# A change to a kernel

A Trainium2 kernel in Tile. Each change is traced through the code before it is run; then its result is given, and at the end why.

## The inputs

From the reference program:

~~~python
D_MODEL = 1024
BATCH = 1
SEQ = 512
DEPTH = 1
DEC_BATCH = 8
DEC_SEQ = 1
PAST_LEN = 1024
PAGE_SIZE = 128
ATT_GROUPS = ((128, 1), (512, 4), (2048, 16))
N_GROUPS = 3
ATT_HEADS = 8
ATT_HEAD_DIM = 64
ATT_WIDTH = N_GROUPS * ATT_HEADS * ATT_HEAD_DIM
ATT_OUT = ATT_HEADS * ATT_HEAD_DIM
HG_HEADS = 8
HG_DK = 128
HG_DV = D_MODEL // HG_HEADS
HG_CHUNK = 64
PEER_HEADS = 8
PEER_KEYS = 128
PEER_EXPERTS = PEER_KEYS * PEER_KEYS
PEER_TOPK = 16
PEER_QDIM = 256
PEER_HALF = PEER_QDIM // 2
PEER_BLOCK = 256
EPS = 1e-6
IN_SPLITS = (ATT_WIDTH, ATT_WIDTH, ATT_WIDTH, HG_HEADS * HG_DK, HG_HEADS * HG_DK, HG_HEADS * HG_DV, HG_HEADS * HG_DV, D_MODEL, D_MODEL)
IN_WIDTH = sum(IN_SPLITS)
IN_OFFSETS = tuple(int(o) for o in np.cumsum(IN_SPLITS)[:-1])
kernel_name = 'hybrid_dilswa_hgrn2_peer_step'
_drawn_inputs = setup_inputs
def setup_inputs(seed: int = 0) -> dict:
    key = jax.random.key(seed)
    ks = iter(jax.random.split(key, 32))
    def nrm(shape, scale=1.0):
        return jax.random.normal(next(ks), shape, jnp.float32) * scale
    def gain(shape):
        return 1.0 + 0.02 * jax.random.normal(next(ks), shape, jnp.float32)
    kv_tail = (2, ATT_HEADS, ATT_HEAD_DIM)
    return {
        'x_prompt': nrm((BATCH, SEQ, D_MODEL)),
        'x_sample': nrm((DEC_BATCH, DEC_SEQ, D_MODEL)),
        'cache_kv_w128': nrm((DEPTH, DEC_BATCH, min(ATT_GROUPS[0][0], PAST_LEN)) + kv_tail),
        'cache_kv_w512': nrm((DEPTH, DEC_BATCH, min(ATT_GROUPS[1][0], PAST_LEN)) + kv_tail),
        'cache_kv_w2048': nrm((DEPTH, DEC_BATCH, min(ATT_GROUPS[2][0], PAST_LEN)) + kv_tail),
        'state_hgrn': nrm((DEPTH, DEC_BATCH, HG_HEADS, HG_DK, HG_DV), 0.5),
        'c_prompt': nrm((BATCH, D_MODEL)),
        'c_sample': nrm((DEC_BATCH, D_MODEL)),
        'w_ada': nrm((DEPTH, D_MODEL, 6 * D_MODEL), 0.5 * D_MODEL ** -0.5),
        'b_ada': nrm((DEPTH, 6 * D_MODEL), 0.02),
        'norm1_w': gain((DEPTH, D_MODEL)),
        'norm2_w': gain((DEPTH, D_MODEL)),
        'w_in': nrm((DEPTH, D_MODEL, IN_WIDTH), D_MODEL ** -0.5),
        'q_norm_w': gain((DEPTH, ATT_HEAD_DIM)),
        'k_norm_w': gain((DEPTH, ATT_HEAD_DIM)),
        'hg_lb_logits': nrm((DEPTH + 1, HG_HEADS * HG_DK)),
        'hg_norm_w': gain((DEPTH, HG_DV)),
        'w_br_a': nrm((DEPTH, ATT_OUT, D_MODEL), ATT_OUT ** -0.5),
        'w_br_b': nrm((DEPTH, HG_HEADS * HG_DV, D_MODEL), (HG_HEADS * HG_DV) ** -0.5),
        'w_o': nrm((DEPTH, D_MODEL, D_MODEL), D_MODEL ** -0.5),
        'w_peer_q': nrm((DEPTH, D_MODEL, PEER_HEADS * PEER_QDIM), D_MODEL ** -0.5),
        'peer_subkeys': nrm((DEPTH, 2, PEER_KEYS, PEER_HALF), PEER_HALF ** -0.5),
        'peer_u': nrm((DEPTH, PEER_EXPERTS, D_MODEL), D_MODEL ** -0.5),
        'peer_v': nrm((DEPTH, PEER_EXPERTS, D_MODEL), PEER_HEADS ** -0.5),
    }
def setup_inputs(seed=0):
    import zlib
    import numpy as np
    out = dict(_drawn_inputs(seed))
    spreads = {}
    factors = {'cache_kv_w128': 5.661,
     'cache_kv_w512': 5.106,
     'cache_kv_w2048': 7.142,
     'norm1_w': 2.874,
     'norm2_w': 18.774,
     'q_norm_w': 8.0,
     'k_norm_w': 4.185,
     'hg_norm_w': 8.0}
    for name, (base, spread) in spreads.items():
        noise = np.random.default_rng([zlib.crc32(name.encode()), seed]).standard_normal(out[name].shape)
        drawn = base * np.exp(spread * noise) if base else spread * noise
        out[name] = __import__('jax').numpy.asarray(drawn.astype(out[name].dtype))
    for name, factor in factors.items():
        out[name] = (out[name] * factor).astype(out[name].dtype)
    return out
~~~

## The kernel

This version passes the check below. Parts that the changes do not touch are left out, as marked.

~~~python
from contextlib import ExitStack
from functools import partial
import numpy as np
import concourse.bass as bass
import concourse.tile as tile
from concourse import mybir
from concourse.masks import make_identity
from concourse._compat import with_exitstack
F32 = mybir.dt.float32
F32R = mybir.dt.float32r
BF16 = mybir.dt.bfloat16
I32 = mybir.dt.int32
U32 = mybir.dt.uint32
U8 = mybir.dt.uint8
AF = mybir.ActivationFunctionType
ALU = mybir.AluOpType
AX = mybir.AxisListType
PSUM = bass.MemoryType.PSUM
DRAM = bass.MemoryType.DRAM
P = 128
D = 1024
KC = D // P
NT = 512
NS = 8
N = NT + NS
NH = N // 2
EPS = 1e-6
NEG = -1.0e30
LEVELS = (64, 32, 16, 8, 4, 2, 1)
NSP = 52
UAHEAD = 2
MO = (2,) * 8 + (0,) * 8
MH = (0,) * 8
NB = 3 * P
NCAND = 4 * 16 + 12 * 4
GI = 4
SPANS = ((0, 0, 64, 256), (0, 32, 96, 320), (64, 64, 128, 416), (64, 96, 128, 480))
RAW = 4
LAG = 4
PLAIN = (0, 1)
GT = ((0,),(1,),(2,),(3,),(),(4,),(5,),(6,))
GL = (7,)
HD = (1, 3, 5, 7)
QKV = 12
QB = 1
NB_ = dict(sq=1, rs=2, shi=2, slo=2)
GU = (0, 1, 2, 4, 5, 6, 8, 9, 10, 12, 13, 14)
def shape_constants():
    j = np.arange(P)
    t = np.arange(NT)
    m0 = np.full((P, 4, NT), NEG, np.float32)
    for r in range(4):
        d = (r + 4 * j)[:, None] - t[None, :]
        m0[:, r][(d >= 0) & (d <= 128)] = 0.0
    d = j[:, None] - j[None, :]
    m12 = np.full((P, 2, P), NEG, np.float32)
    m12[:, 0][d >= 0] = 0.0
    m12[:, 1][(d >= 0) & (d % 4 == 0)] = 0.0
    lv = np.zeros((P, len(LEVELS) + 2, 64), np.float32)
    s = j[:, None]
    for i, L in enumerate(LEVELS):
        q = j[j // L % 2 == 1][None, :]
        lv[:, i] = (s // (2 * L) == q // (2 * L)) & (s // L % 2 == 0)
    lv[:, -2:] = (s == j[None, :]).reshape(P, 2, 64)
    reset = np.ones((P, NT), np.float32)
    reset[:, ::P] = 0.0
    iota = np.broadcast_to(np.arange(P, dtype=np.float32), (P, P)).copy()
    bd = np.zeros((P, P), np.float32)
    bd[:64, :64] = bd[64:, 64:] = 1.0 / 64
    return {"m0": m0.reshape(P, -1), "m12": m12.reshape(P, -1), "lv": lv.reshape(P, -1),
            "reset": reset, "iota": iota, "bd": bd}
@with_exitstack
def layer(ctx, tc, A, O, K):
    nc = tc.nc
    act, dve, pool, pe, dma, dma2 = nc.scalar, nc.vector, nc.gpsimd, nc.tensor, nc.sync, nc.sync
    cp = ctx.enter_context(tc.tile_pool(name="cp", bufs=1))
    dr = ctx.enter_context(tc.tile_pool(name="dr", bufs=1, space=DRAM))
    ident = cp.tile([P, P], F32, name="ident")
    make_identity(nc, ident)
    eps = cp.tile([P, 1], F32, name="eps")
    pool.memset(eps, EPS)
    ones_d = cp.tile([P, P], F32, name="ones_d")
    pool.memset(ones_d, 1.0 / D)
    iota = cp.tile([P, P], F32, name="iota")
    cols = cp.tile([P, 84], F32, name="cols")
    modsT = cp.tile([P, 48, 10], F32, name="modsT")
    cT = cp.tile([P, KC, 10], F32, name="cT")
    c20 = cp.tile([P, KC, 20], F32R, name="c20")
    a1 = cp.tile([P, KC, 9], F32, name="a1")
    a2 = cp.tile([P, KC, 9], F32, name="a2")
    lb = cp.tile([P, 8], F32, name="lb")
    oml = cp.tile([P, 8], F32, name="oml")
    wq8 = cp.tile([P, 1], F32, name="wq8")
    d_x = dr.tile([4, P, D], F32, name="d_x")
    d_xs = dr.tile([NS, D], F32, name="d_xs")
    d_g2 = dr.tile([10, D], F32, name="d_g2")
    d_s = dr.tile([KC, 2, P, N], F32, name="d_s")
    d_q = dr.tile([NS, 3, 512], F32, name="d_q")
    d_kv = dr.tile([NS, 3, 2, 512], F32, name="d_kv")
    d_hv = dr.tile([8, NS, P], F32, name="d_hv")
    d_h2 = dr.tile([NS, D], F32, name="d_h2")
    d_si = dr.tile([NS, 8, 16], I32, name="d_si")
    d_sg = dr.tile([NS, 8, 16], F32, name="d_sg")
    d_ge = dr.tile([NSP, P, NB], F32, name="d_ge")
    d_G = dr.tile([NB // 32, P, P * 32], F32, name="d_G")
    def col(i):
        return cols[:, i:i + 1]
    C_B, C_N1, C_N2, C_L0, C_L1, C_Q, C_K, C_HG = 0, 48, 56, 64, 72, 80, 81, 82
    def split(hi, lo, src, eng=None, first=None):
        if first:
            first.tensor_copy(hi, src)
        else:
            act.activation(hi, src, AF.Copy)
        return (eng or dve).tensor_tensor(out=lo, in0=src, in1=hi.bitcast(F32), op=ALU.subtract)
    psums = ExitStack()
    pP = psums.enter_context(tc.tile_pool(name="pP", bufs=2, space=PSUM))
    banks = [psums.enter_context(tc.tile_pool(name="pA", bufs=4, space=PSUM))]
    wp = ctx.enter_context(tc.tile_pool(name="wp", bufs=3, side="right"))
    yb = ctx.enter_context(tc.tile_pool(name="yb", bufs=1, side="right"))
    mix = ExitStack()
    xp = mix.enter_context(tc.tile_pool(name="xp", bufs=1, side="right"))
    hs_ = ExitStack()
    fp = hs_.enter_context(tc.tile_pool(name="fp", bufs=1))
    def bank(name="pa"):
        return banks[-1].tile([P, 512], F32, tag="pa", name=name)
    def pair_bank():
        return pP.tile([P, 2, 512], F32, tag="pp", name="pp")
    def half(ps):
        return ps[:, :, :NH]
    def two(t):
        return t.rearrange("p (s n) -> p s n", s=2)
    def yblk(name):
        return yb.tile([P, N], F32, tag="yb", name=name, bufs=6)
    def wtile(tag, dt, bufs=3, pl=None):
        return (pl or wp).tile([P, KC * P], dt, tag=tag, name=tag, bufs=bufs)
    def wload(src, kc, width, eng=None, first=None, pl=None, bufs=(RAW, 3)):
        raw = wtile("raw", F32, bufs[0], pl)
        r = raw[:, :kc * width].rearrange("p (k c) -> p k c", k=kc)
        dma.dma_start(r, src)
        hi, lo = wtile("whi", F32R, bufs[1], pl), wtile("wlo", F32R, bufs[1], pl)
        n = kc * width
        split(hi[:, :n], lo[:, :n], raw[:, :n], eng, first)
        return [x[:, :n].rearrange("p (k c) -> p k c", k=kc) for x in (hi, lo)]
    def proj(src, kc, xhi, xlo, eng=None, w=None):
        whi, wlo = w or wload(src, kc, P, eng)
        ps = pair_bank()
        for k in range(kc):
            first, last = k == 0, k == kc - 1
            for w, x, n in ((whi, xhi, 0), (whi, xlo, 1), (wlo, xhi, 2)):
                for s in range(2):
                    pe.matmul(ps[:, s, :NH], w[:, k, :], x[:, k, s * NH:(s + 1) * NH],
                              start=first and n == 0, stop=last and n == 2)
        return ps
    def mods(slabs, pl=None, between=None):
        def columns(s, pb):
            n = 10 if pl and 1 in PLAIN else 20
            ps, pt = pb[:, :256], pb[:, 256:]
            mrow = yblk("mrow")[:n, :256]
            act.activation(mrow, ps[0:n, :256], AF.Copy)
            for i in range(2):
                pe.transpose(out=pt[:, i * n:i * n + n], in_=mrow[:, i * P:(i + 1) * P], identity=ident[:n, :n])
            p3 = pt[:, :2 * n].rearrange("p (i n) -> p i n", i=2)
            m3 = modsT[:, 2 * s:2 * s + 2]
            dve.tensor_tensor(out=m3, in0=p3[:, :, 0:10], in1=cols[:, 2 * s:2 * s + 2, None].to_broadcast([P, 2, 10]), op=ALU.add)
            if n == 20:
                dve.tensor_tensor(out=m3, in0=p3[:, :, 10:20], in1=m3, op=ALU.add)
            return s
        last = None
        for s in slabs:
            pb = bank("pm") if pl else pair_bank()[:, 0]
            for k2 in (1, 0):
                src = A["w_ada"][s, k2]
                if pl and k2 in PLAIN:
                    raw = wtile("raw", F32, 6, pl).rearrange("p (k c) -> p k c", k=4)
                    dma.dma_start(raw, src)
                    for k in range(4):
                        pe.matmul(pb[0:10, :256], cT[:, k2 * 4 + k, :], raw[:, k, :], start=k2 == 1 and k == 0,
                                  stop=k2 == 0 and k == 3)
                    continue
                whi, wlo = wload(src, 4, 256, pool if k2 and not pl else None, None, pl, (6 if pl else RAW, 3))
                for k in range(4):
                    kk = k2 * 4 + k
                    pe.matmul(pb[0:20, :256], c20[:, kk, :], whi[:, k, :], start=k2 == 1 and k == 0, stop=False)
                    pe.matmul(pb[0:10, :256], c20[:, kk, 0:10], wlo[:, k, :], start=False, stop=k2 == 0 and k == 3)
            if between and last:
                between()
                between = None
            if last:
                yield columns(*last)
            last = s, pb
        yield columns(*last)
    def gain(a, sc0, w0, c0=0, n=KC):
        dve.scalar_tensor_tensor(out=a[:, c0:c0 + n], in0=modsT[:, sc0 + c0:sc0 + c0 + n, 0:9], scalar=1.0,
                                 in1=cols[:, w0 + c0:w0 + c0 + n, None].to_broadcast([P, n, 9]),
                                 op0=ALU.add, op1=ALU.mult)
    def modulate_samples(hs, a, sh0, hi, lo):
        dve.tensor_mul(hs, hs, a[:, :, 1:9])
        dve.tensor_add(hs, hs, modsT[:, sh0:sh0 + 8, 1:9])
        split(hi[:, :, NT:], lo[:, :, NT:], hs)
    def modulate_chunk(c, t, x, rs, a, sh0, hi, lo, eng):
        dve.scalar_tensor_tensor(out=t, in0=x, scalar=a[:, c, 0:1], in1=rs[:, :NT], op0=ALU.mult, op1=ALU.mult)
        dve.tensor_scalar(t, t, modsT[:, sh0 + c, 0:1], None, op0=ALU.add)
        split(hi[:, c, :NT], lo[:, c, :NT], t, eng)
    hT_hi = fp.tile([P, KC, N], F32R, name="hT_hi")
    hT_lo = fp.tile([P, KC, N], F32R, name="hT_lo")
    with tc.tile_pool(name="st", bufs=1) as st:
        dma.dma_start(cT, A["cT"])
        sg = st.tile([P, KC, 10], F32, name="sg")
        act.activation(sg, cT, AF.Sigmoid)
        dve.tensor_mul(cT, cT, sg)
        act.activation(c20[:, :, 0:10], cT, AF.Copy)
        dve.tensor_tensor(out=c20[:, :, 10:20], in0=cT, in1=c20[:, :, 0:10].bitcast(F32), op=ALU.subtract)
        xT = st.tile([P, KC, N], F32, name="xT")
        hs = st.tile([P, KC, NS], F32, name="hs")
        rs = st.tile([P, N], F32, name="rs")
        def small():
            dma.dma_start(cols[:, :83], A["cols"])
            nc.scalar.dma_start(iota, K["iota"])
            dve.tensor_scalar(wq8, col(C_Q), 0.125, None, op0=ALU.mult)
        def norms():
            for c in range(KC):
                dma.dma_start(xT[:, c], A["xT"][:, c])
            pr = [bank("pr") for _ in range(2)]
            for c in range(KC):
                sq = st.tile([P, N], F32, tag="sq", name="sq", bufs=2)
                act.activation(sq, xT[:, c], AF.Square)
                for s in range(2):
                    pe.matmul(pr[s][:, :NH], ones_d, sq[:, s * NH:(s + 1) * NH], start=c == 0, stop=c == KC - 1)
            for s in range(2):
                act.activation(rs[:, s * NH:(s + 1) * NH], pr[s][:, :NH], AF.Sqrt, bias=eps)
# ... lines 231 to 240 left out
    att = xp.tile([P, 4, N], F32, name="att")
    ph_ = ExitStack()
    hb = ph_.enter_context(tc.tile_pool(name="hb", bufs=1))
    def hblk(name):
        return hb.tile([P, N], F32, tag="hb", name=name, bufs=12)
    def wcol(c0):
        return A["w_in"][c0 // P]
# ... lines 248 to 254 left out
        def finish():
            for s in range(2):
                ps = bank("pn")
                for i, t in enumerate(parts):
                    pe.matmul(ps[:, :NH], lhsT, t[:, s * NH:(s + 1) * NH], start=i == 0, stop=i == len(parts) - 1)
                act.activation(rs[:, s * NH:(s + 1) * NH], ps[:, :NH], AF.Sqrt, bias=eps)
            dve.reciprocal(rs, rs)
            dve.scalar_tensor_tensor(out=x, in0=x, scalar=w, in1=rs, op0=ALU.mult, op1=ALU.mult)
        return finish
    def r4(t):
        return t[:, :NT].rearrange("p (j r) -> p r j", r=4)
    mx = hb.tile([P, 8], F32, name="mx", bufs=1)
    e0 = hb.tile([P, 8], F32, name="e0", bufs=1)
    e1 = hb.tile([P, 8], F32, name="e1", bufs=1)
# ... lines 269 to 277 left out
    with tc.tile_pool(name="at", bufs=2) as at:
        m0 = at.tile([P, 4, NT], BF16, name="m0", bufs=1)
        m12 = at.tile([P, 256], F32, name="m12", bufs=1)
        bd_ = at.tile([P, P], F32, name="bd_", bufs=1)
        bd = at.tile([P, P], F32R, name="bd", bufs=1)
# ... lines 283 to 288 left out
        for hp in range(4):
            q, k, v, vtm = {}, {}, {}, {}
            for g in range(3):
                for t, dst, w in ((0, q, wq8), (1, k, col(C_K)), (2, v, None)):
                    ps = proj(wcol(t * 1536 + g * 512 + hp * P), KC, hT_hi, hT_lo)
                    x = at.tile([P, N], F32, tag="qkv", name="x", bufs=QKV)
# ... lines 295 to 297 left out
                    if w is not None:
                        finish = norm_bc(x, bd, w, lambda n, dt: at.tile([P, N], dt, tag=n, name=n, bufs=NB_[n]))
                    dst[g] = x
                vt = at.tile([P, 4, P], F32, tag=f"vt{g}", name="vt", bufs=1)
# ... lines 302 to 312 left out
                qt = at.tile([NS, 3, P], F32, tag="qt", name="qt", bufs=2)
# ... lines 314 to 316 left out
            qs_, ks_ = ([at.tile([P, NT], F32R, tag=f"{n}{hh}", name=n, bufs=QB) for hh in range(2)] for n in ("qs", "ks"))
            k_lo = at.tile([P, NT], F32R, tag="k_lo", name="k_lo", bufs=QB)
# ... lines 319 to 325 left out
            for r in range(4):
                po = bank("po")
                for hh in range(2):
# ... lines 329 to 335 left out
                    sm = at.tile([P, 768], F32, tag="sm", name="sm")
                    st4 = at.tile([P, 4], F32, tag="st4", name="st4", bufs=4)
# ... lines 338 to 343 left out
                    rl = at.tile([P, 1], F32, tag="rl", name="rl", bufs=4)
                    dve.reciprocal(rl, st4[:, 3:4])
                    dve.tensor_scalar(sm, sm, rl, None, op0=ALU.mult)
                    pt = at.tile([P, 544], F32, tag="pt", name="pt")
# ... lines 348 to 362 left out
    def decode_attention(da, hp_):
        caches = (A["cache_kv_w128"], A["cache_kv_w512"], A["cache_kv_w2048"])
        dil, nrow = (1, 4, 16), (128, 128, 67)
        def taps(b, i, g, name):
            t = da.tile([P, 512], F32, tag="tap", name=name, bufs=4)
            n = 128 if g < 2 else 64
            src = caches[g][0, b, :, i].rearrange("(t d) h e -> t d (h e)", d=dil[g])[:, 0]
            dma2.dma_start(t[:n], src)
            if g == 2:
                dma2.dma_start(t[64:67], d_kv[b, :, i])
            return t
        sc = da.tile([P, 3, 64], F32, name="sc", bufs=1)
        for b in range(NS):
            for g in range(3):
                kt = taps(b, 0, g, "kt")
                n = nrow[g]
                qb = da.tile([P, 512], F32, tag="qb", name="qb", bufs=2)
# ... lines 380 to 383 left out
                pr = da.tile([P, 512], F32, tag="pr", name="pr", bufs=1)
# ... lines 385 to 391 left out
        pr = da.tile([64, 323], F32, name="pr2", bufs=1)
        s4 = da.tile([64, 4], F32, name="s4", bufs=1)
# ... lines 394 to 402 left out
        pw = da.tile([P, 3, 64], F32, name="pw", bufs=1)
# ... lines 404 to 406 left out
        one_v = da.tile([P, 1], F32, name="one_v", bufs=1)
# ... lines 408 to 419 left out
    hg = mix.enter_context(tc.tile_pool(name="hgo", bufs=1, side="right")).tile([P, KC, N], F32, name="hg")
    with tc.tile_pool(name="da", bufs=2) as da, tc.tile_pool(name="hgp", bufs=2) as hp_:
        lv = hp_.tile([P, 9 * 64], U8, name="lv", bufs=1)
        reset = hp_.tile([P, NT], BF16, name="reset", bufs=1)
        ones_v = hp_.tile([P, P], F32, name="ones_v", bufs=1)
        pool.memset(ones_v, 1.0 / P)
        pool.dma_start(reset, K["reset"])
        def t2(name, bufs=None):
            return hp_.tile([P, N], F32, tag="t2", name=name, bufs=14)[:, :NT]
        w = hp_.tile([P, 9 * 64], F32, name="w", bufs=1)
        dma2.dma_start(w, K["lv"])
        dve.tensor_copy(lv, w)
        def t128(t):
            return t[:, :NT].rearrange("p (a c) -> p a c", c=P)
        def gates(c):
            for i in range(2):
                ps = proj(wcol(8704 + i * D + c * P), KC, hT_hi, hT_lo)
                y = yblk("y")
                act.activation(two(y), half(ps), AF.Sigmoid)
                dma2.dma_start(d_s[c, i], y)
        for h in range(8):
            if h == 4:
                decode_attention(da, hp_)
            def hcol(i):
                return wcol(4608 + i * D + h * P)
# ... lines 445 to 481 left out
            vs = hp_.tile([NS, P], F32, tag="vs", name="vs")
# ... lines 483 to 525 left out
            for a in range(4):
# ... lines 527 to 532 left out
                new = hp_.tile([P, P], F32, tag="state", name="state", bufs=2)
# ... lines 534 to 540 left out
            ss = hp_.tile([P, NS, P], F32, tag="ss", name="ss", bufs=1)
            dma2.dma_start(ss, A["state_hgrn"][h])
            vb = hp_.tile([P, NS, P], F32, tag="vb", name="vb", bufs=1)
# ... lines 544 to 551 left out
            ob = hp_.tile([P, N], F32, tag="t2", name="ob", bufs=14)
            act.activation(ob[:, :NT], po, AF.Copy)
            dve.tensor_copy(ob[:, NT:], pos[:, :NS])
            norm_bc(ob, ones_v, col(C_HG), lambda n, dt: hp_.tile([P, N], dt, tag="t2", name=n, bufs=14))()
# ... lines 556 to 564 left out
    xp2 = hs_.enter_context(tc.tile_pool(name="xp2", bufs=1))
    yp = mix.enter_context(tc.tile_pool(name="yp", bufs=1, side="right"))
    a_hi = xp2.tile([P, 4, N], F32R, name="a_hi")
    a_lo = xp2.tile([P, 4, N], F32R, name="a_lo")
    g_hi = xp2.tile([P, KC, N], F32R, name="g_hi")
    g_lo = xp2.tile([P, KC, N], F32R, name="g_lo")
    y_hi = yp.tile([P, KC, N], F32R, name="y_hi")
    y_lo = yp.tile([P, KC, N], F32R, name="y_lo")
# ... lines 573 to 589 left out
    lp2 = ctx.enter_context(tc.tile_pool(name="lp2", bufs=1))
    h_hi = lp2.tile([P, KC, N], F32R, name="h_hi")
    h_lo = lp2.tile([P, KC, N], F32R, name="h_lo")
    h3 = lp2.tile([P, D], F32, name="h3")
    accs = lp2.tile([NS, D], F32, name="accs")
    sel3 = lp2.tile([P, 3, 8, 16], F32, name="sel3")
    idx3 = lp2.tile([P, P], I32, name="idx3")
    one = lp2.tile([P, 1], F32, name="one")
    pool.memset(one, 1.0)
    idx_s = lp2.tile([P, 8], I32, name="idx_s")
    g_s = lp2.tile([P, 8], F32, name="g_s")
    d_s8 = lp2.tile([P, 8], F32, name="d_s8")
    by16 = lp2.tile([P, NS], F32, name="by16")
    dve.tensor_reduce(out=by16, in_=ident.rearrange("p (b j) -> p b j", j=16), op=ALU.add, axis=AX.X)
    d3 = lp2.tile([P, P], F32, name="d3")
    tks = ExitStack()
    tk = tks.enter_context(tc.tile_pool(name="tk", bufs=1))
    lps = ExitStack()
    lp = lps.enter_context(tc.tile_pool(name="lp", bufs=1))
    xT = lp.tile([P, KC, N], F32, name="x1T")
    skT = tk.tile([P, 2, P], F32, name="skT")
    dma2.dma_start(skT, A["skT"])
    pr = [bank("pr") for _ in range(2)]
    def squares(c):
        sq = yblk("sq")
        act.activation(sq, xT[:, c], AF.Square)
        for s in range(2):
            pe.matmul(pr[s][:, :NH], ones_d, sq[:, s * NH:(s + 1) * NH], start=c == 0, stop=c == KC - 1)
    for c in range(KC):
# ... lines 619 to 624 left out
        xc = lp.tile([P, N], F32, tag="xc", name="xc", bufs=3)
# ... lines 626 to 635 left out
    sp = ctx.enter_context(tc.tile_pool(name="sp", bufs=1, side="right"))
    acc3 = sp.tile([P, D], F32, name="acc3")
# ... lines 638 to 644 left out
    def wq_load(i):
        raws[i] = wtile("raw", F32, RAW)
        dma.dma_start(raws[i].rearrange("p (k c) -> p k c", k=KC), A["w_peer_q"][i])
    def wq_split(i):
        hi, lo = wtile("whi", F32R), wtile("wlo", F32R)
        split(hi, lo, raws.pop(i), pool)
        wq.append([x.rearrange("p (k c) -> p k c", k=KC) for x in (hi, lo)])
    wq_load(2)
    wq_load(3)
    def rows_out(dst, src, n):
        pt = pair_bank()
        for c in range(KC):
            pe.transpose(out=pt[:n, c // 4, c % 4 * P:(c % 4 + 1) * P], in_=src(c), identity=ident)
        t = lp.tile([P, D], F32, tag="xrow", name="xrow", bufs=2)
        act.activation(t[:n].rearrange("p (s n) -> p s n", s=2), pt[:n], AF.Copy)
        dma2.dma_start(dst, t[:n])
    for t in range(2):
        rows_out(d_x[t], lambda c: xT[:, c, t * P:(t + 1) * P], P)
    hs = lp.tile([P, KC, NS], F32, name="hs")
    ht = lp.tile([P, KC, P], F32, name="ht")
# ... lines 665 to 668 left out
    def second(c, t):
        sh = modsT[:, 24 + c, 0:1]
        dve.scalar_tensor_tensor(out=h_lo[:, c, :NT], in0=t, scalar=sh, in1=h_hi[:, c, :NT].bitcast(F32), op0=ALU.add, op1=ALU.subtract)
        dve.tensor_scalar(ht[:, c], t[:, NB:NT], sh, None, op0=ALU.add)
# ... lines 673 to 689 left out
    def tile3():
        p3 = pair_bank()
        for c in range(KC):
            pe.transpose(out=p3[:, c // 4, c % 4 * P:(c % 4 + 1) * P], in_=ht[:, c], identity=ident)
        act.activation(h3.rearrange("p (s n) -> p s n", s=2), p3, AF.Copy)
        rows_out(d_h2, lambda c: hs[:, c], NS)
# ... lines 696 to 699 left out
    tk1 = tk1s.enter_context(tc.tile_pool(name="tk1", bufs=1))
    us, ut, ges = {}, {}, {}
    def load_u(i):
        t = wtile("raw", F32, RAW)
        dma.dma_start(t, A["uT"][i].rearrange("p k c -> p (k c)"))
        us[i] = t
    def split_u(i, eng):
        ur, u_hi, u_lo = us.pop(i), wtile("whi", F32R), wtile("wlo", F32R)
        split(u_hi, u_lo, ur, eng)
        ut[i] = [x.rearrange("p (k c) -> p k c", k=KC) for x in (u_hi, u_lo)]
    def dense(i):
        u_hi, u_lo = ut.pop(i)
        ph = bank("ph")
        for k in range(KC):
            for n, (w, x) in enumerate(((u_hi, h_hi), (u_hi, h_lo), (u_lo, h_hi))):
                pe.matmul(ph[:, :NB], w[:, k], x[:, k, :NB], start=k == 0 and n == 0, stop=k == KC - 1 and n == 2)
        ges[i] = ge = yblk("ge")[:, :NB]
        def gelu():
            act.activation(ge, ph[:, :NB], AF.Gelu_apprx_tanh)
            if i < NSP:
                nc.scalar.dma_start(d_ge[i], ge)
        return gelu
    done = [0, 0, 0]
    gelus = []
    def ahead(eng, wait=False):
        for k, f, n in ((2, load_u, 3), (1, lambda i: split_u(i, eng), 2)):
            while done[k] < min(NSP, done[0] + n):
                f(done[k])
                done[k] += 1
        if done[0] < NSP:
            gelus.append(dense(done[0]))
            done[0] += 1
            if not wait:
                gelus.pop(0)()
    def best16(n, x, vals, idx, size, tag, pools=None):
        y = (pools or tk1).tile([P, size], F32, tag=tag, name="y", bufs=2)
        dve.max(out=vals[:, 0:8], in_=x)
        dve.max_index(out=idx[:, 0:8], in_max=vals[:, 0:8], in_values=x)
        dve.match_replace(out=y[:n], in_to_replace=vals[:, 0:8], in_values=x, imm_value=-3.0e38)
        dve.max(out=vals[:, 8:16], in_=y[:n])
        dve.max_index(out=idx[:, 8:16], in_max=vals[:, 8:16], in_values=y[:n])
    def candidates(out, v1, v2, n, T):
        for a0, na, nb, o in ((0, 4, 16, 0), (4, 12, 4, 64)):
            dve.tensor_tensor(out=out[:, :, o:o + na * nb].rearrange("p t (a b) -> p t a b", b=nb),
                              in0=v1[:, :, a0:a0 + na, None].to_broadcast([n, T, na, nb]),
                              in1=v2[:, :, None, :nb].to_broadcast([n, T, na, nb]), op=ALU.add)
    def resolve(n, H, pos_, ix_, out, pools, bufs):
        pp = pools.tile([P, 2, H, 16], U32, tag=f"pp{H}", name="pp", bufs=bufs)
        pf = pools.tile([P, 3, H, 16], F32, tag=f"pf{H}", name="pf", bufs=bufs)
        far = pools.tile([P, H, 16], U8, tag=f"far{H}", name="far", bufs=bufs)
        dve.tensor_scalar(far[:n], pos_, 64, None, op0=ALU.is_ge)
        for p, (near, away) in enumerate(((4, 2), (15, 3))):
            op = ALU.bitwise_and if p else ALU.logical_shift_right
            e3 = pools.tile([P, H, 16, 16], BF16, tag=f"e3{H}", name="e3", bufs=bufs)
# ... lines 754 to 758 left out
            pb = pools.tile([P, H, 16], BF16, tag=f"pb{H}", name="pb", bufs=bufs)
# ... lines 760 to 767 left out
    def weights(n, H, w, pools):
        sm = pools.tile([P, 2, H], F32, tag=f"sm{H}", name="sm")
        dve.tensor_reduce(out=sm[:n, 0], in_=w, op=ALU.add, axis=AX.X)
        dve.reciprocal(sm[:n, 1], sm[:n, 0])
        dve.tensor_tensor(out=w, in0=w, in1=sm[:n, 1, :, None].to_broadcast([n, H, 16]), op=ALU.mult)
    ssel = tk1.tile([64, 3, 1, 16], F32, name="ssel")
    qs = tk1.tile([P, 2, NS, 8], F32, name="qs")
    val = tk1.tile([P, 4, 8, 2, 16], F32, name="val")
    ix = tk1.tile([P, 4, 8, 2, 16], U32, name="ix")
    sval = tk1.tile([64, 2, 16], F32, name="sval")
    six = tk1.tile([64, 2, 16], U32, name="six")
    tk2s = ExitStack()
    tk2 = tk2s.enter_context(tc.tile_pool(name="tk2", bufs=1))
    def scores(i, q):
        h, p = divmod(i, 2)
        pt = bank("pt")
        for t in range(4):
            pe.matmul(pt[:, t * P:(t + 1) * P], q[:, t * P:(t + 1) * P], skT[:, p], start=True, stop=True)
        sc = tk2.tile([P, NT], F32, tag="sc", name="sc", bufs=4)
        act.activation(sc, pt, AF.Copy)
        return h, p, sc
    def best_keys(h, p, sc):
        for t in (3, 0, 1, 2):
            best16(P, sc[:, t * P:(t + 1) * P], val[:, t, h, p], ix[:, t, h, p], P, "y1", tk2)
    before = None
    for i in range(16):
        if i + 4 < 16:
            wq_load(i + 4)
        elif i > 12:
            load_u(i - 13)
            done[2] += 1
        ps = proj(None, KC, h_hi, h_lo, None, wq.pop(0)) if i else q0
        if i < 14:
            wq_split(i + 2)
        else:
            split_u(i - 14, pool)
            done[1] += 1
        q = yblk("q")
        act.activation(two(q), half(ps), AF.Copy)
        pool.tensor_copy(qs[:, i % 2, :, i // 2], q[:, NT:])
        if before:
            best_keys(*scores(*before))
        before = i, q
    ahead(pool)
    best_keys(*scores(*before))
    pt = bank("pt")
    for p in range(2):
        pe.matmul(pt[:64, p * P:(p + 1) * P], qs[:, p].rearrange("e b h -> e (b h)"), skT[:, p], start=True, stop=True)
    sc = tk2.tile([P, NT], F32, tag="sc", name="sc", bufs=4)
    act.activation(sc[:64, :256], pt[:64, :256], AF.Copy)
    ahead(pool)
    for p in range(2):
        best16(64, sc[:64, p * P:(p + 1) * P], sval[:, p], six[:, p], P, "y1", tk2)
    tk2s.close()
    def choose(n, H, v1, v2, ix_, top, pos, out):
        cand = tk1.tile([P, H, NCAND], F32, tag=f"cand{H}", name="cand", bufs=1)[:n]
        candidates(cand, v1, v2, n, H)
        yield
        for h in range(H):
            best16(n, cand[:, h], top[:, h], pos[:, h], NCAND, "y2")
            yield
        w = out(0)
        dve.tensor_tensor(out=w, in0=top, in1=top[:, :, 0:1].to_broadcast([n, H, 16]), op=ALU.subtract)
        act.activation(w, w, AF.Exp)
        yield from resolve(n, H, pos, ix_, out, tk1, 1)
        weights(n, H, w, tk1)
        yield
    def choose_tile(t, sel):
        top = tk1.tile([P, 8, 16], F32, tag="top", name="top", bufs=1)
        pos = tk1.tile([P, 8, 16], U32, tag="pos", name="pos", bufs=1)
        yield from choose(P, 8, val[:, t, :, 0], val[:, t, :, 1], lambda p: ix[:, t, :, p], top, pos, lambda i: sel[:, i])
    steps = [0, 0]
    def gather(tab, idx):
        t = sp.tile([P, D], F32, tag="gat", name="gat", bufs=6)
        pool.indirect_dma_start(out=t, out_offset=None, in_=A[tab][0], in_offset=bass.IndirectOffsetOnAxis(ap=idx, axis=0))
        return t
    def chosen_samples():
        stop_ = tk1.tile([64, 1, 16], F32, name="stop_")
        spos = tk1.tile([64, 1, 16], U32, name="spos")
        yield from choose(64, 1, sval[:, None, 0], sval[:, None, 1], lambda p: six[:, None, p], stop_, spos, lambda i: ssel[:, i])
        sidx = tk1.tile([64, 16], I32, name="sidx")
        dve.scalar_tensor_tensor(out=sidx, in0=ssel[:, 1, 0], scalar=128.0, in1=ssel[:, 2, 0], op0=ALU.mult, op1=ALU.add)
        dma.dma_start(d_si.rearrange("b h k -> (b h) k"), sidx)
        dma.dma_start(d_sg.rearrange("b h k -> (b h) k"), ssel[:, 0, 0])
        dma.dma_start(idx_s, d_si.rearrange("b h (i k) -> (b h i) k", i=2))
        dma.dma_start(g_s, d_sg.rearrange("b h (i k) -> (b h i) k", i=2))
    pend = []
    def later(f, lag=LAG):
        pend.append(f)
        while len(pend) > lag:
            pend.pop(0)()
    def chosen(n, nb, idx, h, dots, g, acc):
        junk = sp.tile([P, D], BF16, tag="junk", name="junk", bufs=1)
        def dot(s, ug):
            dve.scalar_tensor_tensor(out=junk, in0=ug, scalar=1.0, in1=h, op0=ALU.mult, op1=ALU.mult,
                                     accum_out=dots[:, s:s + 1])
            if s % nb == nb - 1:
                sl = slice(s + 1 - nb, s + 1)
                act.activation(dots[:, sl], dots[:, sl], AF.Gelu_apprx_tanh)
                dve.tensor_mul(dots[:, sl], dots[:, sl], g[:, sl])
        def add(s, vg):
            if s == 0:
                dve.tensor_scalar(acc, vg, dots[:, 0:1], None, op0=ALU.mult)
            else:
                dve.scalar_tensor_tensor(out=acc, in0=vg, scalar=dots[:, s:s + 1], in1=acc, op0=ALU.mult, op1=ALU.add)
        for su in range(n + nb + LAG):
            sv = su - nb - LAG
            if su < n:
                later(partial(dot, su, gather("peer_u", idx[:, su:su + 1])))
            if sv >= 0:
                later(partial(add, sv, gather("peer_v", idx[:, sv:sv + 1])))
            yield
    def chain():
        yield from chosen(P, 16, idx3, h3, d3, sel3[:, 0].rearrange("p h k -> p (h k)"), acc3)
        hb = sp.tile([P, D], F32, tag="gat", name="hb", bufs=6)
        for b in range(NS):
            nc.scalar.dma_start(hb[16 * b:16 * b + 16], d_h2[b:b + 1].to_broadcast([16, D]))
        acc_s = sp.tile([P, D], F32, tag="gat", name="acc_s", bufs=6)
        yield from chosen(8, 8, idx_s, hb, d_s8, g_s, acc_s)
        def total():
            for d in range(2):
                ps = bank("psum")
                pe.matmul(ps[:NS], by16, acc_s[:, d * 512:(d + 1) * 512], start=True, stop=True)
                act.activation(accs[:, d * 512:(d + 1) * 512], ps[:NS], AF.Copy)
        later(total)
        later(lambda: None, 0)
    sparse = chain()
    n_sparse = P + 16 + LAG + 16 + LAG
    def step():
        steps[1] += 1
        return next(sparse, 0) is None
    for k, _ in enumerate(choose_tile(3, sel3)):
        if k % 3 == 0:
            ahead(pool)
    dve.scalar_tensor_tensor(out=idx3, in0=sel3[:, 1].rearrange("p h k -> p (h k)"), scalar=128.0,
                             in1=sel3[:, 2].rearrange("p h k -> p (h k)"), op0=ALU.mult, op1=ALU.add)
    gp_ = ExitStack()
    gp = gp_.enter_context(tc.tile_pool(name="gp", bufs=1))
    oas, obs, pgs, sels, stages_ = {}, {}, {}, {}, {}
    def new_sel():
        return tk1.tile([P, 3, 8, 16], F32, tag="sel", name="sel", bufs=1)
    def turn(t, sel):
        pt = bank("pt")
        for i in range(3):
            pe.transpose(out=pt[:, i * P:(i + 1) * P], in_=sel[:, i].rearrange("p h k -> p (h k)"), identity=ident)
        sels[t] = tk1.tile([P, 3, P], F32, tag="selT", name="selT", bufs=2)
        act.activation(sels[t].rearrange("p i n -> p (i n)"), pt[:, :384], AF.Copy)
    def one_hots(g):
        t, n = g // 32, g % 32 * 4
        oas[g], obs[g] = (gp.tile([P, 4, P], F32, tag=x, name=x, bufs=3) for x in ("oa", "ob"))
        for o, i in ((oas[g], 2), (obs[g], 1)):
            dve.tensor_tensor(out=o, in0=iota[:, None, :].to_broadcast([P, 4, P]),
                              in1=sels[t][:, i, n:n + 4, None].to_broadcast([P, 4, P]), op=ALU.is_equal)
    def weighed(g):
        t, n = g // 32, g % 32 * 4
        for j in range(4):
            act.activation(oas[g][:, j], oas[g][:, j], AF.Copy, scale=sels[t][:, 0, n + j:n + j + 1])
    def spread(g):
        if g % 2 == 0:
            pgs[g // 2] = pair_bank()
        oa, ob = oas.pop(g), obs.pop(g)
        for j in range(4):
            pe.matmul(pgs[g // 2][:, g % 2, j * P:(j + 1) * P], oa[:, j], ob[:, j], start=True, stop=True)
    def staged(b):
        if b % 4 == 0:
            stages_[b // 4] = gp.tile([P, P, 32], F32, tag="stage", name="stage", bufs=2)
        st = stages_[b // 4]
        n0 = b % 4 * 8
        act.activation(st[:, :, n0:n0 + 8], pgs.pop(b).rearrange("p s (n i) -> p i (s n)", i=P), AF.Copy)
        if b % 4 == 3:
            nc.scalar.dma_start(d_G[b // 4], st.rearrange("p i n -> p (i n)"))
    sel = new_sel()
    for k, _ in enumerate(choose_tile(0, sel)):
        if k % 3 == 0:
            ahead(pool)
    turn(0, sel)
    one_hots(0)
    one_hots(1)
    ahead(dve)
    weighed(0)
    for b in range(48):
        t, b_ = divmod(b, 16)
        if b_ == 0:
            sel = new_sel() if t < 2 else None
            pieces, n_pieces = (choose_tile(t + 1, sel), 16) if t < 2 else (chosen_samples(), 9)
            got = 0
        while got < n_pieces * (b_ + 1) / 14:
            got += 1
            next(pieces, None)
        if b_ == 14:
            for _ in pieces:
                pass
            if t < 2:
                turn(t + 1, sel)
        for s in range(2):
            g = 2 * b + s
            if g + 2 < 96:
                one_hots(g + 2)
            if g + 1 < 96:
                weighed(g + 1)
            spread(g)
            if s == 0 and gelus:
                gelus.pop(0)()
            if s == 0 and b:
                staged(b - 1)
        if b_ in GU:
            ahead(dve, True)
        if b % 4 == 3:
            step()
    staged(47)
    while gelus:
        gelus.pop(0)()
    gp_.close()
    tk1s.close()
    tks.close()
    vp = ctx.enter_context(tc.tile_pool(name="vp", bufs=2))
    cs, vr, vs, gts = {}, {}, {}, {}
    def load(i):
        if i < NSP:
            ges[i] = yblk("ge")[:, :NB]
            dma.dma_start(ges[i], d_ge[i])
        else:
            load_u(i)
        if i % GI == 0:
            gts[i // GI] = vp.tile([P, NB // 32, GI * 32], F32, tag=f"gt{i >= NSP}", name="gt", bufs=2)
            dma.dma_start(gts[i // GI], d_G[:, :, i * 32:(i + GI) * 32].rearrange("b p x -> p b x"))
        vr[i] = vp.tile([P, D], F32, tag="vr", name="vr", bufs=3)
        dma.dma_start(vr[i], A["peer_v"][0, i * P:(i + 1) * P])
    order = sorted(range(P), key=lambda i: (i + 0.5) / NSP if i < NSP else (i - NSP + 0.5) / (P - NSP))
    for i in order[:4]:
        load(i)
    while done[0] < NSP:
        ahead(dve)
    psums.close()
    pacc = ctx.enter_context(tc.tile_pool(name="pacc", bufs=1, space=PSUM))
    banks.append(ctx.enter_context(tc.tile_pool(name="pH", bufs=2, space=PSUM)))
    acc = [pacc.tile([P, 512], F32, name=f"acc{i}") for i in range(6)]
    def b32(t):
        return t.rearrange("p (b n) -> p b n", n=32)
    def split_v(i):
        vs[i] = [vp.tile([P, D], F32R, tag=n, name=n, bufs=3) for n in ("vhi", "vlo")]
        split(*vs[i], vr.pop(i), dve)
    def weighted(i):
        ge = ges[i]
        dve.tensor_mul(b32(ge), b32(ge), gts[i // GI][:, :, (i % GI) * 32:(i % GI + 1) * 32])
        cs[i] = [vp.tile([P, NB], F32R, tag=n, name=n, bufs=3) for n in ("chi", "clo")]
        act.activation(cs[i][0], ge, AF.Copy)
    def second_part(i):
        c_hi, c_lo = cs[i]
        dve.tensor_tensor(out=c_lo, in0=ges.pop(i), in1=c_hi.bitcast(F32), op=ALU.subtract)
    def out_block(i, first, last):
        c_hi, c_lo = cs.pop(i)
        v_hi, v_lo = vs.pop(i)
        for n, (a, b) in enumerate(((c_hi, v_hi), (c_hi, v_lo), (c_lo, v_hi))):
            for t in range(3):
                for d in range(2):
                    pe.matmul(acc[2 * t + d], a[:, t * P:(t + 1) * P], b[:, d * 512:(d + 1) * 512],
                              start=first and n == 0, stop=last and n == 2)
    pace = [2 if i < NSP else 3 for i in order]
    rows = [(k < P) + (20 <= k < 148) + (148 <= k < 156) + (160 <= k) for k in range(n_sparse)]
    before = steps[1]
    def stages(j):
        def at(k):
            return order[j + k] if 0 <= j + k < P else None
        if j >= 0 and at(4) is not None:
            load(at(4))
        if at(3) is not None and at(3) >= NSP:
            split_u(at(3), dve)
        if at(2) is not None:
            split_v(at(2))
            if at(2) >= NSP:
                dense(at(2))()
        if at(1) is not None:
            second_part(at(1))
        if at(2) is not None:
            weighted(at(2))
        while j >= 0 and steps[1] < n_sparse and sum(rows[before:steps[1]]) < sum(rows[before:]) * sum(pace[:j + 1]) / sum(pace[:-4]):
            step()
        if j >= 0:
            out_block(at(0), j == 0, j == P - 1)
    for j in range(-3, P):
        stages(j)
    while step():
        pass
    order_.__exit__(None, None, None)
    def x_rows(src, n):
        x = sp.tile([P, D], F32, tag="gat", name="x", bufs=6)
        dma.dma_start(x[:n], src)
        return x
    g2b = vp.tile([P, D], F32, tag="vr", name="g2b", bufs=3)
    dma.dma_start(g2b, d_g2[0:1].to_broadcast([P, D]))
    g2s = x_rows(d_g2[1:9], NS)
    xs = x_rows(d_xs, NS)
    dve.tensor_mul(accs, accs, g2s[:NS])
    dve.tensor_add(accs, accs, xs[:NS])
    dma.dma_start(O["y_sample"], accs)
    x = x_rows(d_x[3], P)
    dve.tensor_mul(acc3, acc3, g2b)
    dve.tensor_add(acc3, acc3, x)
    dma.dma_start(O["y_prompt"][3], acc3)
    xo = [x_rows(d_x[t], P) for t in range(3)]
    for t in range(3):
        for d in range(2):
            cols_ = slice(d * 512, (d + 1) * 512)
            y = yblk("y")[:, :512]
            dve.tensor_mul(y, acc[2 * t + d], g2b[:, cols_])
            pool.tensor_tensor(out=y, in0=y, in1=xo[t][:, cols_], op=ALU.add)
            dma.dma_start(O["y_prompt"][t][:, cols_], y)
def blocks(w, width=P):
    rows, columns = w.shape
    return w.reshape(rows // P, P, columns // width, width).transpose(2, 1, 0, 3)
def laid_out(a):
    rows = [a[n].reshape(-1, P) for n in ("b_ada", "norm1_w", "norm2_w", "hg_lb_logits")]
    rows += [np.tile(a[n].reshape(1, -1), (1, 2)) for n in ("q_norm_w", "k_norm_w")] + [a["hg_norm_w"].reshape(1, P)]
    x = np.concatenate([a["x_prompt"][0], a["x_sample"][:, 0]], axis=0)
    c = np.concatenate([a["c_prompt"], a["c_sample"], a["c_prompt"]], axis=0)
    out = {n: a[n] for n in ("cache_kv_w128", "cache_kv_w512", "cache_kv_w2048", "peer_u", "peer_v")}
    out["cols"] = np.concatenate(rows, axis=0).T
    out["xT"] = x.reshape(N, KC, P).transpose(2, 1, 0)
    out["cT"] = c.reshape(10, KC, P).transpose(2, 1, 0)
    out["state_hgrn"] = a["state_hgrn"][0].transpose(1, 2, 0, 3)
    out["skT"] = a["peer_subkeys"][0].transpose(2, 0, 1)
    out["w_ada"] = a["w_ada"][0].reshape(2, 4, P, 24, 256).transpose(3, 0, 2, 1, 4)
    for n in ("w_in", "w_br_a", "w_br_b", "w_o", "w_peer_q"):
        out[n] = blocks(a[n][0])
    out["uT"] = a["peer_u"][0].reshape(P, P, KC, P).transpose(0, 3, 2, 1)
    return {n: np.ascontiguousarray(v) for n, v in out.items()}
_OUTS = [("y_prompt", (4, P, D)), ("y_sample", (NS, D)), ("kv0", (2, 4, P, P + NS)), ("kv1", (2, 4, P, N)), ("kv2", (2, 4, P, N)),
         ("hgrn_p", (8, P, P)), ("hgrn_s", (8, P, NS, P))]
def as_returned(o):
    kv_p, kv_s = [], []
    for g in range(3):
        t = o[f"kv{g}"].transpose(3, 0, 1, 2).reshape(-1, 2, 8, 64)
        kv_p.append(t[None, None, :-NS])
        kv_s.append(t[None, -NS:, None])
    res = [o["y_prompt"].reshape(1, NT, D), o["y_sample"][:, None], *kv_p, o["hgrn_p"][None, None], *kv_s, o["hgrn_s"].transpose(2, 0, 1, 3)[None]]
    return tuple(np.ascontiguousarray(v) for v in res)
def kernel(**inputs):
    import concourse.bacc as _bacc
    from concourse.bass_utils import run_bass_kernel_spmd as _run
    nc = _bacc.Bacc("TRN2", target_bir_lowering=False, num_devices=1)
    arrays, A, O, K = {}, {}, {}, {}
    for name, a in laid_out({n: np.asarray(v) for n, v in inputs.items()}).items():
        arrays["in_" + name] = a
        A[name] = nc.dram_tensor("in_" + name, a.shape, mybir.dt.from_np(a.dtype), kind="ExternalInput").ap()
    for name, a in shape_constants().items():
        arrays["c_" + name] = a
        K[name] = nc.dram_tensor("c_" + name, a.shape, mybir.dt.from_np(a.dtype), kind="ExternalInput").ap()
    for name, shape in _OUTS:
        O[name] = nc.dram_tensor("out_" + name, shape, F32, kind="ExternalOutput").ap()
    with tile.TileContext(nc) as tc:
        layer(tc, A, O, K)
    r = _run(nc, [arrays], core_ids=[0])
    return as_returned({name: r.results[0]["out_" + name] for name, _ in _OUTS})
~~~

## The check

Each version is built for the chip and then run in the instruction-level simulator with its race detector on. The run must end, and the outputs must be finite and agree with the reference within bounds. A version can fail by a data race, a semaphore race, a deadlock, NaN or inf, wrong values, a read of memory that it has not written, or a refusal by the build. The simulator fills memory that was never written with NaN and refuses most reads of bytes that still belong to an earlier tile. Tile gives a tile its slot at its first write; tiles of one tag take their slots in the order in which the code first writes them, while other ready work may be reordered; a deadlock over slots is found when the kernel is built.

## Change 1, to the kernel above

~~~diff
--- before.py
+++ after.py
@@ -27,7 +27,7 @@
 EPS = 1e-6
 NEG = -1.0e30
 LEVELS = (64, 32, 16, 8, 4, 2, 1)
-NSP = 52
+NSP = 56
 UAHEAD = 2
 MO = (2,) * 8 + (0,) * 8
 MH = (0,) * 8
@@ -982,22 +982,25 @@
     tks.close()
     vp = ctx.enter_context(tc.tile_pool(name="vp", bufs=2))
     cs, vr, vs, gts = {}, {}, {}, {}
-    def load(i):
+    def load_products(i):
         if i < NSP:
             ges[i] = yblk("ge")[:, :NB]
             dma.dma_start(ges[i], d_ge[i])
         else:
             load_u(i)
+    def load(i):
         if i % GI == 0:
             gts[i // GI] = vp.tile([P, NB // 32, GI * 32], F32, tag=f"gt{i >= NSP}", name="gt", bufs=2)
             dma.dma_start(gts[i // GI], d_G[:, :, i * 32:(i + GI) * 32].rearrange("b p x -> p b x"))
         vr[i] = vp.tile([P, D], F32, tag="vr", name="vr", bufs=3)
         dma.dma_start(vr[i], A["peer_v"][0, i * P:(i + 1) * P])
     order = sorted(range(P), key=lambda i: (i + 0.5) / NSP if i < NSP else (i - NSP + 0.5) / (P - NSP))
-    for i in order[:4]:
+    for i in order[:3]:
         load(i)
     while done[0] < NSP:
         ahead(dve)
+    for i in order[:3]:
+        load_products(i)
     psums.close()
     pacc = ctx.enter_context(tc.tile_pool(name="pacc", bufs=1, space=PSUM))
     banks.append(ctx.enter_context(tc.tile_pool(name="pH", bufs=2, space=PSUM)))
@@ -1029,7 +1032,8 @@
     def stages(j):
         def at(k):
             return order[j + k] if 0 <= j + k < P else None
-        if j >= 0 and at(4) is not None:
+        if j >= -1 and at(4) is not None:
+            load_products(at(4))
             load(at(4))
         if at(3) is not None and at(3) >= NSP:
             split_u(at(3), dve)
~~~

### Trace

1. The diff, in order.
 - `NSP = 56`: the `d_ge` shape, the bounds in `ahead`, the store test in `gelu`, `order`, `pace`, the `gt{i >= NSP}` tags.
 - `load` is split: `load_products` holds the `ges` (tag "yb") or `load_u` (tag "raw") half; `load` keeps `gts` and `vr`.
 - The prefetch is `order[:3]`; its products move behind `while done[0] < NSP`.
 - In `stages` the guard becomes `j >= -1`, with both loads.

2. Does `d_ge` cover the added indices? `d_ge = dr.tile([NSP, P, NB]...)` grows to 56 rows. `gelu` stores if `i < NSP`, and `load_products` reads if `i < NSP`. Rows 0..55 are written provided `done[0]` reaches 56, which `while done[0] < NSP: ahead(dve)` forces. `kernel` and `laid_out` do not name NSP. This closes. SBUF gains no tile.

3. `GI = 4` and `if i % GI == 0` fetches a group's `gt`. Could 56 start in mid-group? 56 = 14·4, so no group straddles. Sparse groups are 0..13, dense groups 14..31. Each class ascends in `order`, so the first member always comes first.

4. `order` by hand: 56 (0.0069), 0 (0.0089), 57 (0.0208), 1 (0.0268), 58 (0.0347), 2 (0.0446), 59 (0.0486), then 3 and 60, both at 3.5/56 = 4.5/72 = 0.0625. The tie is harmless, because either order keeps both classes ascending.

5. The remaining `ahead` trips. Two calls follow the key search, one precedes `weighed(0)`, and 3·12 = 36 come from `GU`; the two `choose_tile` loops add about six each, though `resolve` is partly left out. That leaves roughly five blocks for the final loop. A trip at `done[0] = 51` loads U 53, splits 52 and runs `dense(51)`; the last runs `dense(55)`. `gelus` was emptied beforehand, so each trip appends one and pops it. "raw" slots free at `split_u`, "whi"/"wlo" at `dense`, "pa" banks and "yb" at the gelu and its store. The loop uses no closed pool: `tk1` and `gp` do not serve `ahead`.

6. Can the early `load` calls stall the sync queue ahead of those U loads? `load(56)`, `load(0)`, `load(57)` write three `vr` tiles with `bufs=3`, `gts[14]` and `gts[0]`. None needs a slot that later work must free. `d_G` is complete after `staged(47)`. No cycle forms here; a fourth `vr` would have waited on `split_v`, traced later.

7. Do the moved products exist before use? After the loop, 56 and 57 go to `us`, and `ges[0]` is refilled from `d_ge[0]`.
 - j=-3: `split_u(56)`.
 - j=-2: `at(2)` is 56: `split_v`, `dense`, then `weighted(56)` with `gts[14]` present.
 - j=-1: `at(4)` is order[3] = 1: `load_products(1)`, `load(1)`. Its `vr` is the fourth and takes the slot freed by `split_v(56)` at j=-2. Then `split_u(57)`, `split_v(0)`, `second_part(56)`, `weighted(0)`.
 - j=0: order[4] = 58 loads; the fifth `vr` reuses the slot `split_v(0)` freed.
 Index 3 loads at j=-1, 4 at j=0, so none is skipped or doubled. At the end `at(4)` is None from j=124.

8. Slots in a middle trip. "yb": sparse tiles for at(1)..at(4) and a dense one at at(2), at most five below six; `second_part` releases them. "raw": dense at(4) and at(3), two of four. "gt" tags: two buffers, one group in use and one arriving.

9. Could a stale `ges[i]` be used? `dense(55)` leaves `ges[55]` as its PSUM-fed block, but `load_products(55)` replaces it before `weighted(55)`. The DRAM read follows the store through `d_ge`, a Tile-tracked tile. The Trainium skill says that two DMAs are not ordered by their queue and need the completion semaphore; Tile derives that wait from the traced write and read.

10. PSUM: `psums.close()` comes after every gelu of the loop. `load_products` touches no PSUM. The `acc` groups still start at j=0 and stop at j=127.

11. Pace: `n_sparse` = 168 is independent of NSP, `steps[1] < n_sparse` bounds the loop, and `while step()` drains the rest.

12. Forecast: the riskiest access is the refill of `ges[i]` from `d_ge` for late indices, closed by the forced loop and `if i < NSP`. The lines around `order_` are left out. No fault is found, so a pass is expected.

Verdict before the run: it passes the check (chance of passing: 90 in 100).

### Result

The version passed the check. It also gave the right result on a Trainium2 chip.

## Why change 1 passed

A near version deadlocked:

~~~text
DeadlockException: Deadlock detected!
Tile gat_16069 (needed by I-16072, InstDMACopy from kernel.py::842) is waiting for a slot of tag 'gat' (without tag= or offset=, a tile's tag is its name) of pool 'sp' (bufs=6); all of that tag's slots are held by gat_15108, gat_15332, gat_15547, gat_15758, gat_16059, gat_16064.
Tile vr_15781 (needed by I-15782, InstDMACopy from kernel.py::996) is waiting for a slot of tag 'vr' (without tag= or offset=, a tile's tag is its name) of pool 'vp' (bufs=3); all of that tag's slots are held by vr_15773, vr_15777, vr_15779.
If the tiles on a line above must be live at the same time, raise bufs= for their tag or give some of them another tag.
[cut]
~~~

From that version to this one:

~~~diff
--- before.py
+++ after.py
@@ -996,9 +996,9 @@
         dma.dma_start(vr[i], A["peer_v"][0, i * P:(i + 1) * P])
     order = sorted(range(P), key=lambda i: (i + 0.5) / NSP if i < NSP else (i - NSP + 0.5) / (P - NSP))
-    for i in order[:4]:
+    for i in order[:3]:
         load(i)
     while done[0] < NSP:
         ahead(dve)
-    for i in order[:4]:
+    for i in order[:3]:
         load_products(i)
     psums.close()
@@ -1033,5 +1033,5 @@
         def at(k):
             return order[j + k] if 0 <= j + k < P else None
-        if j >= 0 and at(4) is not None:
+        if j >= -1 and at(4) is not None:
             load_products(at(4))
             load(at(4))
~~~

The fragile place is the loading before `while done[0] < NSP: ahead(dve)`. Tag "vr" has `bufs=3`, and a slot is freed only by `split_v`, which first runs in `stages`, after that loop.

The near version's `order[:4]` writes a fourth "vr" tile there. The message shows it: vr_15781 waits while vr_15773, vr_15777 and vr_15779 hold all slots. Its DMA and `load_u` both use `dma`, the sync queue, so the remaining U loads likely stand behind it, if the left-out lines around `order_` keep that queue in the written order. The splits and `dense` blocks that need them, and the work that waits on those, then could not finish. The rest of the cycle is cut, and how the waiting "gat" tile joins it is not shown.

With `order[:3]` the three tiles fit. `j >= -1` loads `order[3]` after `split_v(order[0])` at j=-2, so no index is skipped.

The earlier passing kernel also used `order[:4]`. What likely protected it is `NSP = 52`: if each `choose_tile` loop gives six `ahead` calls (`n_pieces` of 16 suggests it), 51 calls come first and U loads 0 to 51 were already issued. At 56, loads 53, 54 and 55 remain. The rule on tile slots and their order comes from the message and the stated behaviour of Tile; that the U loads stand behind the waiting DMA does not.

The trace in hindsight. The forecast was right. Step 6 decided it: three "vr" tiles for three slots, and a fourth "would have waited on `split_v`". Step 7 followed the fourth tile to j=-1, after `split_v(56)` at j=-2.

Step 8 overcounts in "at most five below six": each index holds one `ges`, so at(1) to at(4) hold at most four. The conclusion stands.

Step 5's count rested on the partly left-out `resolve`, and step 12 left the lines around `order_` open. The pass settles that these did not break the simulated build; the chip run also gave the right result.

To carry over. When a larger count leaves loads to be issued in a later loop, check whether a prefetch written before that loop fills more tiles of a tag than its `bufs`, with the freeing reads only after the loop.
